# A change to a kernel

A Trainium2 kernel in raw Bass. Each change is traced through the code before it is run; then its result is given, and at the end why.

## The inputs

From the reference program:

~~~python
D_MODEL = 2048
BATCH = 1
SEQ = 256
DEPTH = 1
CHUNK = 64
N_MIXERS = 3
HEAD_DIM = 64
ROPE_THETA = 10000.0
MAX_START_FRAME = 4096
RMS_EPS = 1e-6
SUBLN_EPS = 1e-5
MASK_VALUE = -1e30
SWA_WINDOW = 128
SWA_WINDOW_CHUNKS = SWA_WINDOW // CHUNK
SWA_Q_HEADS = D_MODEL // HEAD_DIM
SWA_KV_HEADS = 8
SWA_GROUP = SWA_Q_HEADS // SWA_KV_HEADS
DIFF_HEADS = D_MODEL // (2 * HEAD_DIM)
DIFF_Q_BLOCK = 128
RWKV_HEAD = 64
RWKV_HEADS = D_MODEL // RWKV_HEAD
RWKV_DECAY_LORA = 96
RWKV_AAA_LORA = 96
RWKV_GATE_LORA = 256
RWKV_LNX_EPS = 64e-5
FFN_HIDDEN = ((8 * D_MODEL // 3 + 255) // 256) * 256
N_SWA_LAYERS = (DEPTH + N_MIXERS - 1) // N_MIXERS
N_DIFF_LAYERS = (DEPTH + N_MIXERS - 2) // N_MIXERS
N_RWKV_LAYERS = DEPTH // N_MIXERS
kernel_name = "hybrid_swa_diff_rwkv7_adaln_sandwich"
~~~

The reference program's inputs, by name, type and shape:

~~~text
x: float32 [1, 256, 2048]
c: float32 [1, 2048]
positions: int32 [1, 256]
mod_w: float32 [1, 2048, 12288]
mod_b: float32 [1, 12288]
norm_g: float32 [1, 4, 2048]
ffn_w_in: float32 [1, 2048, 11264]
ffn_w_out: float32 [1, 5632, 2048]
swa_w_qkv: float32 [1, 2048, 3072]
swa_w_o: float32 [1, 2048, 2048]
swa_sinks: float32 [1, 32]
diff_w_qkv: float32 [0, 2048, 6144]
diff_w_o: float32 [0, 2048, 2048]
diff_lambda: float32 [0, 4, 64]
diff_subln_g: float32 [0, 128]
rwkv_mu: float32 [0, 6, 2048]
rwkv_w_rkv: float32 [0, 3, 2048, 2048]
rwkv_w_o: float32 [0, 2048, 2048]
rwkv_w0: float32 [0, 2048]
rwkv_w1: float32 [0, 2048, 96]
rwkv_w2: float32 [0, 96, 2048]
rwkv_a0: float32 [0, 2048]
rwkv_a1: float32 [0, 2048, 96]
rwkv_a2: float32 [0, 96, 2048]
rwkv_g1: float32 [0, 2048, 256]
rwkv_g2: float32 [0, 256, 2048]
rwkv_k_k: float32 [0, 2048]
rwkv_k_a: float32 [0, 2048]
rwkv_r_k: float32 [0, 32, 64]
rwkv_lnx_g: float32 [0, 2048]
rwkv_lnx_b: float32 [0, 2048]
~~~

## The kernel

This version passes the check below. Parts that the changes do not touch are left out, as marked.

~~~python
from contextlib import ExitStack
import concourse.bass as bass
from concourse import mybir
P = 128
F32 = mybir.dt.float32
F32R = mybir.dt.float32r
I32 = mybir.dt.int32
ACT = mybir.ActivationFunctionType
ALU = mybir.AluOpType
AX = mybir.AxisListType
D = 2048
T = 256
HB = T // P
KT = D // P
N = 512
NB = D // N
HD = 64
HALF = HD // 2
CHUNK = 64
QH = D // HD
KVH = 8
KVW = KVH * HD
F = 5632
FB = F // N
FT = F // P
SCALE = float(HD) ** -0.5
RMS_EPS = 1e-6
WP = 4
WRING = 4
SRING = 2
MHALF = D // 2
MPN = 8
MRING = 4
GRING = 4
GP = 4
G_F1 = 40
G_F2 = G_F1 + 2 * WP * FB
SH_M, SC_M, GT_M, SH_F, SC_F, GT_F = (NB * n for n in range(6))
PI_IN = 3.1415925
TWO_PI = (6.28125, 0.0019350051879882812, 3.0199188e-07)
ROUND = 12582912.0
def after(q, s, n=1):
    return q + (s + n) // 4, (s + n) % 4
def build(nc, x, crow, cT, mod_h, pos, invf, mod_w, modbT, gT, w_qkv, w_o, sinks, w_in, w_out, out):
    with ExitStack() as ctx:
        def sb(name, shape, dt=F32):
            return ctx.enter_context(nc.sbuf_tensor(name, shape, dt))
        def sem(name):
            return ctx.enter_context(nc.semaphore(name))
# ... lines 50 to 68 left out
        stat = sb("stat", [P, 16])
        rstd = sb("rstd", [P, 8])
# ... lines 71 to 76 left out
        ctx.enter_context(nc.sbuf_tensor("arena", [P, 80 * 256], F32))
        def at(name, kb, shape, dt=F32):
            return nc.alloc_sbuf_tensor_at(name, shape, dt, offset=base + int(kb * 1024))
# ... lines 80 to 102 left out
        x1 = at("x1", 48, [P, HB, D])
        grow = at("grow", 64, [P, D])
# ... lines 105 to 111 left out
        ps = ctx.enter_context(nc.psum_tensor("ps", [P, 8, N], F32))
        def gated(b, e):
            k = 16 + 2 * (NB * b + e)
            return guT[:, k:k + 2].rearrange("p k t -> p (k t)")
        w_loaded = [sem(f"w_loaded{s}") for s in range(WRING)]
# ... lines 117 to 127 left out
        id_zero, id_done = sem("id_zero"), sem("id_done")
        silu_c = sem("silu_c")
        setup = sem("setup")
        sines = sem("sines")
        tables = sem("tables")
        xsq, xms, xrs, xn, xt, nT_done = (sem(n) for n in ("xsq", "xms", "xrs", "xn", "xt", "nT_done"))
        a1, hf_done, hhi_done, h_ready = (sem(n) for n in ("a1", "hf_done", "hhi_done", "h_ready"))
        half_done, half_evac = sem("half_done"), sem("half_evac")
        rope_a, rope_b, rope_c = sem("rope_a"), sem("rope_b"), sem("rope_c")
        zeros, v_shift = sem("zeros"), sem("v_shift")
        qk_pe, qT_done, kT_done = sem("qk_pe"), sem("qT_done"), sem("kT_done")
        sc_pe, rmax, m_ready, es_sum, es_done = (
            sem(n) for n in ("sc_pe", "rmax", "m_ready", "es_sum", "es_done"))
        p_exp, den_sum, r_ready, p_act = (
            sem(n) for n in ("p_exp", "den_sum", "r_ready", "p_act"))
        pt_pe, pt_act = sem("pt_pe"), sem("pt_act")
        pv_pe, oThi_done, oT_ready = sem("pv_pe"), sem("oThi_done"), sem("oT_ready")
        vc, diag_done, diag_pe, grow_done = sem("vc"), sem("diag_done"), sem("diag_pe"), sem("grow_done")
        ysq, ychain, yms, yrs, z_done = sem("ysq"), sem("ychain"), sem("yms"), sem("yrs"), sem("z_done")
        x1_done, x1sq, n2_act, n2_dve, n2_pe = (sem(n) for n in ("x1_done", "x1sq", "n2_act", "n2_dve", "n2_pe"))
        hf2, hhi2, h2_ready, h2p_ready, a2 = (sem(n) for n in ("hf2", "hhi2", "h2_ready", "h2p_ready", "a2"))
        f_half, silu_done, gu_done, gu_pe, guT_done = (
            sem(n) for n in ("f_half", "silu_done", "gu_done", "gu_pe", "guT_done"))
        gk_hi, gk_lo = sem("gk_hi"), sem("gk_lo")
        y2_bank, y2sq, y2sum, y2ms, y2rs, y2_step, y2_pool, stored = (
            sem(n) for n in ("y2_bank", "y2sq", "y2sum", "y2ms", "y2rs", "y2_step", "y2_pool", "stored"))
        def vector_of(k):
            return k // MPN + (4 if k < 4 * MPN else 8)
        def done_of(n):
            return MPN * (n - 4 if isinstance(n, int) and n < 8 else n - 8)
        def piece_of(j):
            return 2 * (j // 4) + j % 2, j // 2 % 2
        block = ctx.enter_context(nc.Block())
        @block.sync
        def _(sp):
            def load_w(q, s, src, first=False):
                if not first:
                    for done in (hi_done, lo_done):
                        sp.wait_ge(done, 4 * q + s - 3)
                sp.dma_start(raw[:, s], src).then_inc(w_loaded[s], 16)
            def load_g(n, j):
                p = GP * n + j
                if p >= GRING:
                    sp.wait_ge(g_step, p - GRING + 1)
                sp.dma_start(graw[p % GRING], mod_h[n, j]).then_inc(g_loaded[p % GRING], 16)
            def load_m(n, j):
                if not (isinstance(n, int) and n == 4 and j < 4):
                    sp.wait_ge(acc_step, done_of(n) + j - 3)
                f, half = piece_of(j)
                src = mod_w[bass.ds(4 * (n - 4 if isinstance(n, int) and n < 8 else n - 8) + f, 1), :,
                            half * MHALF:(half + 1) * MHALF]
                sp.dma_start(mraw[:, j % 4], src.rearrange("a p k -> p (a k)")).then_inc(m_loaded[j % 4], 16)
            def block_src(w, r, col):
                return w[bass.ds(col, 1), r].rearrange("a p t n -> p (a t) n")
            sp.dma_start(ccol[:, :], cT).then_inc(c_in, 16)
            sp.dma_start(cb[0:1, :], crow).then_inc(cb_in, 16)
            def load_first_w(g):
                load_w(g // 4, g % 4, block_src(w_qkv, g // 3, (NB, NB + 1, 0)[g % 3]), first=g < 4)
            def load_block(g):
                if g < 24:
                    src = block_src(w_qkv, g % 4, g // 4 - 2)
                elif g < 40:
                    n, k = WO_ORDER[g - 24]
                    src = block_src(w_o, k, n)
                else:
                    src = block_src(w_in, g - 40, 0)
                load_w(g // 4, g % 4, src)
            def load_mods(m, count):
                for k in range(m, m + count):
                    load_m(vector_of(k), k % MPN)
            for j in range(GP):
# ... lines 199 to 265 left out
            load_mods(82, 3)
            sp.wait_ge(oT_ready, 8)
            for b in range(HB):
                sp.dma_start(x1[:, b], x[b * P:(b + 1) * P, :]).then_inc(x1_in, 16)
            load_block(38)
            load_mods(85, 3)
            load_block(39)
            load_mods(88, 4)
            load_block(40)
            load_mods(92, 4)
            load_w(10, 1, block_src(w_in, 1, 0))
            load_w(10, 2, block_src(w_in, 2, 0))
            load_w(10, 3, block_src(w_in, 3, 0))
            def f1_ahead(i, with_mod):
                for u in range(2):
                    for s in range(4):
                        col = FB + i if u == 0 else i + 1
                        load_w(11 + 2 * i + u, s, block_src(w_in, s, col))
                        if with_mod:
                            for j in F_MOD[4 * u + s]:
                                load_m(GT_F - 1 + i, j)
            f1_ahead(0, False)
            with sp.Fori(1, 5) as i:
                f1_ahead(i, True)
            with sp.Fori(5, FB - 1) as i:
                f1_ahead(i, False)
            for s in range(4):
                load_w(11 + 2 * (FB - 1), s, block_src(w_in, s, 2 * FB - 1))
            with sp.Fori(0, FT // 4) as i:
                for s in range(4):
                    src = w_out.rearrange("(k s p) (a n) -> s p k a n", p=P, s=4, n=N)[s][:, bass.ds(i, 1)]
                    load_w(G_F2 // 4 + i, s, src)
            for b in range(HB):
                for e in range(NB):
                    if e < POOL_ADDS[b]:
                        sp.wait_ge(y2_pool, POOL_ADDS[0] * b + e + 1)
                    else:
                        sp.wait_ge(y2_step, 5 * b + NB + e - POOL_ADDS[b] + 1)
                    cs = slice(e * N, (e + 1) * N)
                    sp.dma_start(out[b * P:(b + 1) * P, cs], x1[:, b, cs]).then_inc(stored, 16)
            sp.wait_ge(stored, 16 * NB * HB)
        @block.scalar
        def _(act):
            A = nc.scalar.activation
            def hi(q, s):
                act.wait_ge(w_loaded[s], 16 * (q + 1))
                if not (isinstance(q, int) and 4 * q + s < SRING):
                    act.wait_ge(pe_done, 4 * q + s - 1)
                A(whi[:, s % 2], raw[:, s], ACT.Copy).then_inc(hi_done, 1)
            act.dma_start(mbias[:], modbT).then_inc(g_in, 16)
            for b in range(HB):
                act.dma_start(x0[:, b], x[b * P:(b + 1) * P, :]).then_inc(x_in, 16)
            act.dma_start(gcol[:], gT).then_inc(gain_in, 16)
            for dst, src in ((posi, pos), (freq, invf), (sinkp, sinks)):
                act.dma_start(dst[:], src).then_inc(k_in, 16)
            act.wait_ge(c_in, 16)
            act.wait_ge(cz_zero, 1)
            A(ccz[:, :, 0], ccol[:, :], ACT.Silu).then_inc(silu_c, 1)
            for e in range(NB):
                act.wait_ge(cb_pe, e + 1)
                A(cb[:, e * N:(e + 1) * N], ps[:, e], ACT.Silu).then_inc(silu_c, 1)
            act.wait_ge(x_in, 32)
            for b in range(HB):
                A(nT[:, 8 * b:8 * b + 8].rearrange("p k t -> p (k t)"), x0[:, b], ACT.Square,
                  accum_out=ssq[:, b, 0:1]).then_inc(xsq, 1)
            for b in range(HB):
                act.wait_ge(xrs, b + 1)
                A(x0[:, b], x0[:, b], ACT.Copy, scale=rstd[:, b:b + 1]).then_inc(xn, 1)
            def sums_out(n):
                act.wait_ge(g_step, GP * (n + 1))
                if n >= 2:
                    act.wait_ge(reduced, n - 1)
                sums = gacc if n < 4 else gacc2
                A(sums[:, n % 2], ps[:, 6 + n % 2], ACT.Copy).then_inc(g_evac, 1)
            for b in range(HB):
                for r in range(4):
                    act.wait_ge(xt, 4 * b + r + 1)
                    A(nT[:, 4 * r:4 * r + 4, b * P:(b + 1) * P],
                      ps[:, X_BANKS[4 * b + r]].rearrange("p (k t) -> p k t", t=P), ACT.Copy).then_inc(nT_done, 1)
            def half_ready(sig, count, q, b):
                if b == 0:
                    act.wait_ge(sig, count)
                else:
                    act.wait_ge(pe_done, 4 * q + 4)
            sums_out(0)
            for c in range(4):
                act.wait_ge(hf_done, c + 1)
                A(hThi[:, 4 * c:4 * c + 4], nT[:, 4 * c:4 * c + 4], ACT.Copy).then_inc(hhi_done, 1)
                for g in range(3 * c, 3 * c + 3):
                    hi(g // 4, g % 4)
# ... lines 356 to 361 left out
            for e, dst in enumerate((qs, vr, qs)):
                for b in range(HB):
                    act.wait_ge(half_done if b == 0 else pe_done, e + 1 if b == 0 else 10 + e)
                    if e == 2 and b == 0:
                        act.wait_ge(rope_c, 1)
                    A(dst[:, b], ps[:, 2 * e + b], ACT.Copy).then_inc(half_evac, 1)
                if e == 0:
                    hi(3, 0)
# ... lines 370 to 372 left out
            def keys_of(x, t):
                return CHUNK if x == 0 and t < 2 else P
            def probs(i, x):
                act.wait_ge(m_ready, 2 * i + x + 1)
                for u in range(2):
                    for t in range(4):
                        k = keys_of(x, t)
                        p = A(pS[:, x, u, t, 0:k], ps[:, 2 + 2 * x + u, t * P:t * P + k], ACT.Exp,
                              bias=negm[:, x, u, t:t + 1], scale=SCALE, accum_out=den[:, x, u, t:t + 1])
                p.then_inc(p_exp, 1)
                act.wait_ge(es_sum, 2 * i + x + 1)
                A(esink[:, x], esink[:, x], ACT.Exp).then_inc(es_done, 1)
            def pT_out(i):
                for x in range(2):
                    for u in range(2):
                        act.wait_ge(pt_pe, 4 * i + 2 * x + u + 1)
                        A(pT[:, x, u], ps[:, 2 + 2 * x + u], ACT.Copy).then_inc(pt_act, 1)
            def kT_out():
                for e in range(2):
                    act.wait_ge(qk_pe, e + 1)
                    A(kT[:, 2 * e:2 * e + 2].rearrange("p a t -> p (a t)"), ps[:, 4 + e],
                      ACT.Copy).then_inc(kT_done, 1)
            def qT_out(i):
                for e in range(2):
                    act.wait_ge(qk_pe, 2 * i + e + 3)
                    A(qT[:, :, 2 * e:2 * e + 2].rearrange("p c m q -> p m c q"),
                      ps[:, 2 + e].rearrange("p (m c q) -> p m c q", m=2, c=4), ACT.Copy).then_inc(qT_done, 1)
            def oT_out(i):
                for x in range(2):
                    act.wait_ge(pv_pe, 2 * i + x + 1)
                    A(oThi[:, 4 * i:4 * i + 4, x * P:(x + 1) * P],
                      ps[:, 4 + x].rearrange("p (a t) -> p a t", t=P), ACT.Copy).then_inc(oThi_done, 1)
            def hi_of(g):
                hi(g // 4, g % 4)
            def evac_q(i, b):
                if b == 0:
                    act.wait_ge(rope_c, i + 2)
                half_ready(half_done, i + 4, 3 + i, b)
                A(qs[:, b], ps[:, b], ACT.Copy).then_inc(half_evac, 1)
            hi_of(13)
            for i in range(3):
# ... lines 414 to 435 left out
            def copy_y(w, bank):
                for b in range(HB):
                    if b == 0:
                        act.wait_ge(half_done, 7 + w)
                    else:
                        act.wait_ge(pe_done, (32, 33, 36)[w])
                    A(y[:, b, w * N:(w + 1) * N], ps[:, bank + b], ACT.Copy).then_inc(half_evac, 1)
            def square_y(w):
                for b in range(HB):
                    act.wait_ge(half_evac, 12 + 2 * w + b + 1)
                    if w or b:
                        act.wait_ge(ysq, 2 * w + b)
                    A(junk[:, :], y[:, b, w * N:(w + 1) * N], ACT.Square,
                      accum_out=ssq[:, b, w:w + 1]).then_inc(ysq, 1)
# ... lines 450 to 462 left out
            def grow_evac(rnd, b0, n0):
                for e in range(2):
                    act.wait_ge(diag_pe, n0 + 2 * rnd + e + 1)
                    A(grow[:, bass.ds((2 * rnd + e) * N, N)], ps[:, b0 + e],
                      ACT.Copy).then_inc(grow_done, 1)
            hi_of(32)
            hi_of(33)
# ... lines 470 to 483 left out
            def squares_y3(b):
                half_ready(half_done, 10, 9, b)
                A(y[:, b, 3 * N:], ps[:, b], ACT.Square, accum_out=ssq[:, b, 3:4]).then_inc(ysq, 1)
            def squares_x1(b):
                for e in range(4):
                    cs = slice(e * N, (e + 1) * N)
                    act.wait_ge(x1_done, 4 * b + e + 1)
                    A(y[:, b, cs], x1[:, b, cs], ACT.Square, accum_out=ssq[:, b, e:e + 1]).then_inc(x1sq, 1)
            def h2_hi(*steps):
                for n in steps:
                    b, r = H2_STEPS[n]
                    act.wait_ge(hf2, n + 1)
                    A(hThi[:, 4 * r:4 * r + 4, b * P:(b + 1) * P],
                      hf[:, n % 2].rearrange("p (k t) -> p k t", t=P), ACT.Copy).then_inc(hhi2, 1)
            squares_y3(0)
            squares_x1(0)
# ... lines 500 to 504 left out
            act.wait_ge(yrs, 4)
            A(y[:, 1, 0:D // 2], x1[:, 1, 0:D // 2], ACT.Copy, scale=rstd[:, 3:4]).then_inc(n2_act, 1)
            h2_hi(2, 3, 4, 5)
            hi(10, 2)
            h2_hi(6, 7)
            def f1(i, first, tail):
                q = 10 + 2 * i
                for u in range(2):
                    for s in range(4):
# ... lines 514 to 517 left out
                        if u == 0 and s == 1 and not first:
                            act.wait_ge(gu_pe, 2 * i - 1)
                            A(guT[:, bass.ds(4 * i - 4, 4), 0:P],
                              ps[:, 6].rearrange("p (k t) -> p k t", t=P), ACT.Copy).then_inc(guT_done, 1)
                        if u == 0 and s == 3:
                            if not first:
# ... lines 524 to 529 left out
            def gk(i, s):
                act.wait_ge(pe_done, G_F2 + 4 * i + s - 3)
                if isinstance(i, int) and i == 0 and s == 0:
                    act.wait_ge(guT_done, 2 * (FB - 1))
                A(hThi[:, s], guT[:, bass.ds(4 * i + s, 1)].rearrange("p k t -> p (k t)"),
                  ACT.Copy).then_inc(gk_hi, 1)
            f1(0, True, False)
            with act.Fori(1, FB - 1) as i:
                f1(i, False, False)
            f1(FB - 1, False, True)
            act.wait_ge(gu_pe, 2 * FB - 1)
            A(guT[:, 4 * FB - 4:4 * FB, 0:P], ps[:, 6].rearrange("p (k t) -> p k t", t=P),
              ACT.Copy).then_inc(guT_done, 1)
            q2 = G_F2 // 4
            def f2(i, end=False):
                for s in range(4):
                    if s < 3:
                        gk(i, s + 1)
                        hi(*after(q2 + i, s))
                    elif not end:
                        gk(i + 1, 0)
                        hi(*after(q2 + i, s))
            f2(0)
            with act.Fori(1, FT // 4 - 1) as i:
                f2(i)
            act.wait_ge(guT_done, 2 * FB)
            f2(FT // 4 - 1, end=True)
            for n in range(HB * NB):
                act.wait_ge(y2_bank, n + 1)
                A(guT[:, 2 * n:2 * n + 2].rearrange("p k t -> p (k t)"), ps[:, n], ACT.Square,
                  accum_out=ssq[:, n // NB, n % NB:n % NB + 1]).then_inc(y2sq, 1)
        @block.vector
        def _(dve):
            V = nc.vector
            def lo(q, s):
                dve.wait_ge(hi_done, 4 * q + s + 1)
                for k, done in ((slice(0, 2), lo_half), (slice(2, 4), lo_done)):
                    V.tensor_tensor(wlo[:, s % 2, k], raw[:, s, k], whi[:, s % 2, k].bitcast(F32),
                                    ALU.subtract).then_inc(done, 1)
            def mod(n, j):
                f, half = piece_of(j)
                done = done_of(n)
                dst = modT[:, bass.ds(4 * n + f, 1)]
                dve.wait_ge(m_loaded[j % 4], 16 * (done // 4 + j // 4 + 1))
                if half:
                    dve.wait_ge(acc_step, done + j - 1)
                V.tensor_tensor_reduce(mraw[:, j % 4], mraw[:, j % 4], cb[:, half * MHALF:(half + 1) * MHALF],
                                       1.0, dst if half else mbias[:, bass.ds(4 * n + f, 1)],
                                       ALU.mult, ALU.add, dst).then_inc(acc_step, 1)
            count = [0]
            def link(ins):
                count[0] += 1
                ins.then_inc(setup, 1)
                dve.wait_ge(setup, count[0])
            V.memset(ccz[:, :, :], 0.0).then_inc(cz_zero, 1)
            V.memset(ones[:, :], 1.0)
            V.memset(mhalf[:, :], -0.5).then_inc(consts, 1)
            def lo_of(g):
                lo(g // 4, g % 4)
            def mods(m, count):
                for k in range(m, m + count):
                    mod(vector_of(k), k % MPN)
            dve.wait_ge(g_in, 16)
            dve.wait_ge(silu_c, 5)
            mods(0, 4)
            dve.wait_ge(xsq, 2)
            V.tensor_scalar(stat[:, 12:14], ssq[:, :, 0], 1.0 / D, RMS_EPS, ALU.mult, ALU.add).then_inc(xms, 1)
            def modulate(c):
                ks = slice(4 * c, 4 * c + 4)
                dve.wait_ge(reduced, c + 1)
                V.tensor_tensor(modT[:, ks], ps[:, 6 + c % 2, 0:4], mbias[:, ks], ALU.add).then_inc(mod_added, 1)
                dve.wait_ge(acc_step, MPN * (c + 1))
                V.scalar_tensor_tensor(acol[:, ks], modT[:, KT + 4 * c:KT + 4 * c + 4], 1.0, gcol[:, 0, ks],
                                       ALU.add, ALU.mult).then_inc(a1, 1)
                dve.wait_ge(a1, c + 1)
                dve.wait_ge(mod_added, c + 1)
                for k in range(4 * c, 4 * c + 4):
                    ins = V.tensor_scalar(nT[:, k], nT[:, k], acol[:, k:k + 1], modT[:, k:k + 1],
                                          ALU.mult, ALU.add)
                ins.then_inc(hf_done, 1)
            def h_lo(c):
                dve.wait_ge(hhi_done, c + 1)
                V.tensor_tensor(hTlo[:, 4 * c:4 * c + 4], nT[:, 4 * c:4 * c + 4],
                                hThi[:, 4 * c:4 * c + 4].bitcast(F32), ALU.subtract).then_inc(h_ready, 1)
            def rope_parts(n, half_count, dst):
# ... lines 615 to 617 left out
                V.tensor_tensor(dst.rearrange("p b (h d) -> p b h d", d=HD),
                                qs[:].rearrange("p b (h d) -> p b h d", d=HD),
                                ropeC[:].unsqueeze(2).broadcast_to([P, HB, 8, HD]), ALU.mult).then_inc(rope_a, 1)
                for a, b in ((0, HALF), (HALF, 0)):
                    V.tensor_tensor(t4[:, :, :, a:a + HALF], x4[:, :, :, b:b + HALF],
                                    ropeS[:, :, a:a + HALF].unsqueeze(2).broadcast_to([P, HB, 8, HALF]),
                                    ALU.mult).then_inc(rope_b, 1)
                yield
                dve.wait_ge(rope_a, n + 1)
                dve.wait_ge(rope_b, 2 * n + 2)
                V.tensor_tensor(dst, dst, rtmp[:], ALU.add).then_inc(rope_c, 1)
                yield
            mods(4, 4)
            dve.wait_ge(nT_done, 8)
            dve.wait_ge(gain_in, 16)
            for c in range(4):
# ... lines 634 to 661 left out
                if c == 1:
                    dve.wait_ge(sines, 2)
                    V.tensor_copy(ropeC[:, :, HALF:], ropeC[:, :, 0:HALF])
                    V.tensor_scalar(ropeS[:, :, 0:HALF], ropeS[:, :, HALF:], -1.0, None,
                                    ALU.mult).then_inc(tables, 1)
            dve.wait_ge(h_ready, 4)
            V.memset(pS[:, 0, :, 0:2, CHUNK:], 0.0).then_inc(zeros, 1)
# ... lines 669 to 675 left out
            def max_and_sinks(i, x):
# ... lines 677 to 690 left out
                V.tensor_tensor(esink[:, x].rearrange("p u t -> p (u t)"),
                                negm[:, x].rearrange("p u t -> p (u t)"),
                                sinkp[:, 16 * i + 8 * x:16 * i + 8 * x + 8], ALU.add).then_inc(es_sum, 1)
            def denominator(i, u):
                dve.wait_ge(p_exp, 2 * i + u + 1)
                dve.wait_ge(es_done, 2 * i + u + 1)
                V.tensor_tensor(den[:, u], den[:, u], esink[:, u], ALU.add).then_inc(den_sum, 1)
                dve.wait_ge(den_sum, 2 * i + u + 1)
                V.reciprocal(den[:, u], den[:, u]).then_inc(r_ready, 1)
            def oT_lo(i):
                for x in range(2):
                    dve.wait_ge(oThi_done, 2 * i + x + 1)
                    hi4 = oThi[:, 4 * i:4 * i + 4, x * P:(x + 1) * P]
                    V.tensor_tensor(oTlo[:, 4 * i:4 * i + 4, x * P:(x + 1) * P],
                                    ps[:, 4 + x].rearrange("p (a t) -> p a t", t=P), hi4.bitcast(F32),
                                    ALU.subtract).then_inc(oT_ready, 1)
            def gate_mod(c):
                bank = (6, 7, 6, 0)[c]
                cols = slice(2 * KT + 4 * c, 2 * KT + 4 * c + 4)
                dve.wait_ge(reduced, 5 + c)
                V.tensor_tensor(modT[:, cols], ps[:, bank, 0:4], mbias[:, cols], ALU.add).then_inc(mod_added, 1)
            def rope_q(i):
                turned = rope_parts(1 + i, 2 * (3 + i), qr[:])
                next(turned)
                next(turned)
# ... lines 716 to 786 left out
            dve.wait_ge(mod_added, 8)
            V.tensor_tensor(vcol[:, :], modT[:, 2 * KT:3 * KT], gcol[:, 1], ALU.mult).then_inc(vc, 1)
            mods(75, 3)
            lo_of(33)
# ... lines 791 to 796 left out
            mods(88, 4)
            def gate(cols, count):
                dve.wait_ge(grow_done, count)
                V.tensor_tensor(y[:, :, cols], y[:, :, cols],
                                grow[:, cols].unsqueeze(1).broadcast_to([P, HB, cols.stop - cols.start]),
                                ALU.mult).then_inc(z_done, 1)
            def z_last(b):
                dve.wait_ge(ysq, 7 + b)
                V.tensor_tensor(y[:, b, 3 * N:], ps[:, b], grow[:, 3 * N:], ALU.mult).then_inc(z_done, 1)
            def norm_y(b):
                dve.wait_ge(ysq, 7 + b)
                V.tensor_scalar(stat[:, 6 + b:7 + b], ssq[:, b, 3:4], 1.0 / D, stat[:, 4 + b:5 + b], ALU.mult,
                                ALU.add).then_inc(yms, 1)
            def residual(b):
                dve.wait_ge(z_done, 3 + b)
                dve.wait_ge(yrs, 2 * b + 1)
                for e in range(4):
                    cs = slice(e * N, (e + 1) * N)
                    V.scalar_tensor_tensor(x1[:, b, cs], y[:, b, cs], rstd[:, b:b + 1], x1[:, b, cs], ALU.mult,
                                           ALU.add).then_inc(x1_done, 1)
                if b == 1:
                    lo(10, 1)
                dve.wait_ge(x1sq, 4 * b + 4)
                V.tensor_reduce(stat[:, b:b + 1], ssq[:, b], AX.X, ALU.add).then_inc(ychain, 1)
                dve.wait_ge(ychain, 3 + b)
                V.tensor_scalar(stat[:, 8 + b:9 + b], stat[:, b:b + 1], 1.0 / D, RMS_EPS, ALU.mult,
                                ALU.add).then_inc(yms, 1)
            def norm_x1(b, e):
                dve.wait_ge(yrs, 2 * b + 2)
                cs = slice(e * D // 2, (e + 1) * D // 2)
                V.tensor_scalar(y[:, b, cs], x1[:, b, cs], rstd[:, 2 + b:3 + b], None, ALU.mult).then_inc(n2_dve, 1)
            def h2_mod(*steps):
                for n in steps:
                    b, r = H2_STEPS[n]
                    dve.wait_ge(n2_pe, 4 * b + r + 1)
                    if n >= 2:
                        dve.wait_ge(h2p_ready if n % 2 else h2_ready, n // 2)
                    for t in range(4):
                        k = 4 * r + t
# ... lines 836 to 840 left out
            def h2_lo(n):
                b, r = H2_STEPS[n]
                dve.wait_ge(hhi2, n + 1)
                V.tensor_tensor(hTlo[:, 4 * r:4 * r + 4, b * P:(b + 1) * P],
                                hf[:, n % 2].rearrange("p (k t) -> p k t", t=P),
                                hThi[:, 4 * r:4 * r + 4, b * P:(b + 1) * P].bitcast(F32),
                                ALU.subtract).then_inc(h2_ready, 1)
# ... lines 848 to 854 left out
            gate(slice(2 * N, 3 * N), 4)
            V.tensor_reduce(stat[:, 12:14], ssq[:, :, 0:3], AX.X, ALU.add).then_inc(ychain, 1)
            dve.wait_ge(ychain, 1)
            V.tensor_scalar(stat[:, 4:6], stat[:, 12:14], 1.0 / D, RMS_EPS, ALU.mult, ALU.add).then_inc(ychain, 1)
            dve.wait_ge(ychain, 2)
            lo(9, 3)
            dve.wait_ge(acc_step, MPN * 12)
            V.scalar_tensor_tensor(acol[:, :], modT[:, 4 * KT:5 * KT], 1.0, gcol[:, 2], ALU.add,
                                   ALU.mult).then_inc(a2, 1)
            dve.wait_ge(x1_in, 32)
            dve.wait_ge(a2, 1)
# ... lines 866 to 886 left out
            def f1(i, first, with_mod, tail):
# ... lines 888 to 901 left out
                for b in range(HB):
                    if b == 0:
                        dve.wait_ge(f_half, 2 * i + 2)
                    else:
                        dve.wait_ge(pe_done, 4 * (q + 1) + 4)
                    dve.wait_ge(silu_done, 2 * i + b + 1)
                    V.tensor_tensor(gu[:, b], sg[:, b], ps[:, 2 + b], ALU.mult).then_inc(gu_done, 1)
            def gk_low(i, s):
                dve.wait_ge(gk_hi, 4 * i + s + 1)
                V.tensor_tensor(hTlo[:, s], guT[:, bass.ds(4 * i + s, 1)].rearrange("p k t -> p (k t)"),
                                hThi[:, s].bitcast(F32), ALU.subtract).then_inc(gk_lo, 1)
            f1(0, True, False, False)
            for i in range(1, 5):
                f1(i, False, True, False)
            dve.wait_ge(acc_step, MPN * 16)
            dve.wait_ge(diag_done, 2)
            V.tensor_tensor(vcol[:, :], modT[:, 5 * KT:6 * KT], gcol[:, 3], ALU.mult).then_inc(vc, 1)
            with dve.Fori(5, FB - 1) as i:
                f1(i, False, False, False)
            f1(FB - 1, False, False, True)
            dve.wait_ge(gu_pe, 2 * FB)
            V.tensor_copy(guT[:, 4 * FB - 4:4 * FB, P:2 * P],
                          ps[:, 7].rearrange("p (k t) -> p k t", t=P)).then_inc(guT_done, 1)
            q2 = G_F2 // 4
            def f2(i, end=False):
                for s in range(4):
                    if s < 3:
                        gk_low(i, s + 1)
                        lo(*after(q2 + i, s))
                    elif not end:
                        gk_low(i + 1, 0)
                        lo(*after(q2 + i, s))
            f2(0)
            with dve.Fori(1, FT // 4 - 1) as i:
                f2(i)
            f2(FT // 4 - 1, end=True)
            for b in range(HB):
                dve.wait_ge(y2sq, NB * (b + 1))
                V.tensor_reduce(stat[:, 2 + b:3 + b], ssq[:, b], AX.X, ALU.add).then_inc(y2sum, 1)
                dve.wait_ge(y2sum, b + 1)
                V.tensor_scalar(stat[:, 10 + b:11 + b], stat[:, 2 + b:3 + b], 1.0 / D, RMS_EPS, ALU.mult,
                                ALU.add).then_inc(y2ms, 1)
                dve.wait_ge(y2rs, b + 1)
                for e in range(NB):
                    V.scalar_tensor_tensor(gated(b, e), ps[:, NB * b + e], rstd[:, 4 + b:5 + b],
                                           grow[:, e * N:(e + 1) * N], ALU.mult, ALU.mult).then_inc(y2_step, 1)
                for e in range(POOL_ADDS[b], NB):
                    cs = slice(e * N, (e + 1) * N)
                    dve.wait_ge(y2_step, 5 * b + e + 1)
                    V.tensor_tensor(x1[:, b, cs], x1[:, b, cs], gated(b, e), ALU.add).then_inc(y2_step, 1)
        @block.gpsimd
        def _(pool):
            G = nc.gpsimd
            def inv_root(dst, src, done):
                G.tensor_tensor(dst, src, mhalf[:, :], ALU.pow).then_inc(done, 1)
            G.memset(ident[:, :], 0.0).then_inc(id_zero, 1)
            pool.wait_ge(id_zero, 1)
            G.affine_select(out=ident[:, :], in_=ident[:, :], compare_op=ALU.not_equal, fill=1.0, base=0,
                            pattern=[[-1, P]], channel_multiplier=1).then_inc(id_done, 1)
            pool.wait_ge(consts, 1)
            pool.wait_ge(xms, 1)
            for b in range(HB):
                inv_root(rstd[:, b:b + 1], stat[:, 12 + b:13 + b], xrs)
            def diagonals(dst, rnd):
                G.tensor_tensor(dst[:], ident[:].unsqueeze(1).broadcast_to([P, 8, P]),
                                vcol[:, bass.ds(8 * rnd, 8)].unsqueeze(2).broadcast_to([P, 8, P]),
                                ALU.mult).then_inc(diag_done, 1)
            def normalise(i, x):
                pool.wait_ge(r_ready, 2 * i + x + 1)
                for u in range(2):
                    G.tensor_tensor(pS[:, x, u], pS[:, x, u], den[:, x, u].unsqueeze(2).broadcast_to([P, 4, P]),
                                    ALU.mult).then_inc(p_act, 1)
            def load_gate(p):
                if p < 18:
                    pool.wait_ge(g_step, (14, 16)[p - 16])
                else:
                    pool.wait_ge(g_step, p - 1)
                pool.dma_start(graw[(1, 3)[p % 2]], mod_h[p // GP, p % GP]).then_inc(gate_loaded[p % 2], 16)
            load_gate(16)
            load_gate(17)
# ... lines 982 to 1002 left out
            normalise(3, 1)
            pool.wait_ge(vc, 1)
            diagonals(diag1, 0)
            pool.wait_ge(diag_pe, 2)
            diagonals(diag1, 1)
            def rstds(n):
                pool.wait_ge(yms, n + 1)
                dst, src = n % 2 * 2 + n // 2, 6 + n % 2 * 2 + n // 2
                inv_root(rstd[:, dst:dst + 1], stat[:, src:src + 1], yrs)
            def h2_lo(n):
                b, r = H2_STEPS[n]
                pool.wait_ge(hhi2, n + 1)
                G.tensor_tensor(hTlo[:, 4 * r:4 * r + 4, b * P:(b + 1) * P],
                                hf[:, n % 2].rearrange("p (k t) -> p k t", t=P),
                                hThi[:, 4 * r:4 * r + 4, b * P:(b + 1) * P].bitcast(F32),
                                ALU.subtract).then_inc(h2p_ready, 1)
            rstds(0)
            rstds(1)
            rstds(2)
            h2_lo(1)
            rstds(3)
            h2_lo(3)
            h2_lo(5)
            h2_lo(7)
            pool.wait_ge(lo_done, 4 * (10 + 2 * (FB - 1)) + 4)
            pool.wait_ge(vc, 2)
            diagonals(diag3, 0)
            pool.wait_ge(diag_pe, 6)
            diagonals(diag3, 1)
            for b in range(HB):
                pool.wait_ge(y2ms, b + 1)
                inv_root(rstd[:, 4 + b:5 + b], stat[:, 10 + b:11 + b], y2rs)
                for e in range(POOL_ADDS[b]):
                    cs = slice(e * N, (e + 1) * N)
                    pool.wait_ge(y2_step, 5 * b + e + 1)
                    G.tensor_tensor(x1[:, b, cs], x1[:, b, cs], gated(b, e), ALU.add).then_inc(y2_pool, 1)
        @block.tensor
        def _(pe):
            mm = nc.tensor.matmul
            def split_ready(q, s, part):
                if part == 0:
                    pe.wait_ge(hi_done, 4 * q + s + 1)
                    pe.wait_ge(lo_half, 4 * q + s + 1)
                else:
                    pe.wait_ge(lo_done, 4 * q + s + 1)
            def three(dst, hi, lo, s, n, start, stop):
                mm(dst, hi, whi[:, s % 2, n], start=start, stop=False)
                mm(dst, hi, wlo[:, s % 2, n], start=False, stop=False)
                return mm(dst, lo, whi[:, s % 2, n], start=False, stop=stop)
            def project(q, s, hT, lT, bank, half_sig, bank_free=None, slot=None, halves=(0, 1)):
                r = s if slot is None else slot
                for b in halves:
                    if s == 0 and bank_free is not None:
                        pe.wait_ge(bank_free[0], bank_free[1] + b)
                    for t in range(WP):
                        if b == halves[0] and t % 2 == 0:
                            split_ready(q, r, t // 2)
                        k = WP * s + t
                        last = three(ps[:, bank + b], hT[:, k, b * P:(b + 1) * P], lT[:, k, b * P:(b + 1) * P],
                                     r, t, k == 0, k == KT - 1)
# ... lines 1063 to 1066 left out
            def turn(dst, src):
                return nc.tensor.transpose(dst, src, ident[:, :])
            def sums(n, js):
                for j in js:
                    p = GP * n + j
                    pe.wait_ge(g_loaded[p % GRING], 16 * (p // GRING + 1))
                    if n >= 2 and j == 0:
                        pe.wait_ge(mod_added, n - 1)
                    for t in range(4):
                        last = mm(ps[32 * t:32 * t + 32, 6 + n % 2], ccz[:, 4 * j + t],
                                  graw[p % GRING][:, t * N:(t + 1) * N], start=j == 0, stop=j == GP - 1)
                    last.then_inc(g_step, 1)
            def columns(n, bank=None):
                pe.wait_ge(g_evac, n + 1)
                if bank is None:
                    bank = 6 + n % 2
                else:
                    pe.wait_ge(half_evac, 11)
                acc = gacc if n < 4 else gacc2
                for f in range(4):
                    last = mm(ps[:, bank, f:f + 1], acc[:, n % 2, f * P:(f + 1) * P], ones[:, 0:1],
                              start=True, stop=True)
                last.then_inc(reduced, 1)
            def gate_sums(p):
                n, j = p // GP, p % GP
                pe.wait_ge(gate_loaded[p % 2], 16 * ((p - 16) // 2 + 1))
                if j == 0:
                    pe.wait_ge(mod_added, (3, 4, 5, 6)[n - 4])
                for t in range(4):
                    last = mm(ps[32 * t:32 * t + 32, 6 + n % 2], ccz[:, 4 * j + t],
                              graw[(1, 3)[p % 2]][:, t * N:(t + 1) * N], start=j == 0, stop=j == GP - 1)
                last.then_inc(g_step, 1)
# ... lines 1099 to 1128 left out
            def p_turn(i):
                for x in range(2):
                    for u in range(2):
                        pe.wait_ge(p_act, 4 * i + 2 * x + u + 1)
                        for t in range(4):
                            last = turn(ps[:, 2 + 2 * x + u, t * P:(t + 1) * P], pS[:, x, u, t])
                        last.then_inc(pt_pe, 1)
            def k_turn():
                pe.wait_ge(rope_c, 1)
                pe.wait_ge(half_evac, 6)
                for i in range(4):
                    for b in range(HB):
                        last = turn(ps[:, 4 + i // 2, (2 * (i % 2) + b) * P:(2 * (i % 2) + b + 1) * P],
                                    kr[:, b, i * P:(i + 1) * P])
                    if i % 2:
                        last.then_inc(qk_pe, 1)
            def q_turn(i):
                pe.wait_ge(rope_c, i + 2)
                if i:
                    pe.wait_ge(pt_act, 4 * i - 2)
                for pr in range(4):
                    for b in range(HB):
                        last = turn(ps[:, 2 + pr // 2, (2 * (pr % 2) + b) * P:(2 * (pr % 2) + b + 1) * P],
                                    qr[:, b, pr * P:(pr + 1) * P])
                    if pr % 2:
                        last.then_inc(qk_pe, 1)
# ... lines 1155 to 1187 left out
            def q_block(g, halves=(0, 1)):
                i = g // 4 - 3
                project(g // 4, g % 4, hThi, hTlo, 0, half_done, (half_evac, 1 if i == 0 else 5 + 2 * i),
                        halves=halves)
            def o_block(g, halves=(0, 1)):
                n, k = WO_ORDER[g - 24]
                pe.wait_ge(oT_ready, 2 * k + 2)
                bank = (6, 0, 2, 0)[n]
                if n < 2 and k == 0:
                    pe.wait_ge(mod_added, 7 + n)
                free = ((g_evac, 7), (half_evac, 11), (pt_act, 13), (half_evac, 15))[n]
                project(g // 4, k, oThi, oTlo, bank, half_done, free, slot=g % 4, halves=halves)
# ... lines 1200 to 1270 left out
            def spread(src, rnd, bank, n0):
                pe.wait_ge(diag_done, n0 // 2 + rnd + 1)
                for e in range(2):
                    for k in range(4):
                        t = mm(ps[:, bank + e, k * P:(k + 1) * P], ones[:, :], src[:, 4 * e + k],
                               start=True, stop=True)
                    t.then_inc(diag_pe, 1)
# ... lines 1278 to 1289 left out
            def norm_turn(b):
                for r in range(4):
# ... lines 1292 to 1298 left out
                    if b == 1 and bank in H2_BANKS[0:4]:
                        pe.wait_ge(hf2, H2_STEPS.index((0, H2_BANKS.index(bank))) + 1)
                    for t in range(4):
                        k = 4 * r + t
# ... lines 1303 to 1307 left out
            def gu_turn(i):
                for b in range(HB):
                    pe.wait_ge(gu_done, 2 * (i - 1) + b + 1)
                    for t in range(4):
                        last = turn(ps[:, 6 + b, t * P:(t + 1) * P], gu[:, b, t * P:(t + 1) * P])
                    last.then_inc(gu_pe, 1)
            def f1(i, first, with_mod, tail):
                q = 10 + 2 * i
                if first:
                    for pair in ((0, 1), (2,), (3,)):
                        for b in range(HB):
                            if b == 1 and pair == (0, 1):
                                norm_turn(1)
                            for s in pair:
                                n = H2_STEPS.index((b, s))
                                pe.wait_ge(h2p_ready if n % 2 else h2_ready, n // 2 + 1)
                                project(q, s, hThi, hTlo, 0, f_half, halves=(b,))
                else:
# ... lines 1326 to 1343 left out
            def f2(i, first, end):
                def hidden_ready(s):
                    pe.wait_ge(gk_hi, 4 * i + s + 1)
                    pe.wait_ge(gk_lo, 4 * i + s + 1)
                def part(s, b):
                    tok = slice(b * P, (b + 1) * P)
                    for n in range(NB):
                        if b == 0 and n % 2 == 0:
                            split_ready(G_F2 // 4 + i, s, n // 2)
                        if first and s == 0 and b == 0 and n == 0:
                            pe.wait_ge(silu_done, 2 * FB)
                        if first and s == 0 and b == 0 and n == 2:
                            pe.wait_ge(gu_done, 2 * FB)
                        if first and s == 0 and b == 1 and n == 0:
                            pe.wait_ge(grow_done, 8)
                        if first and s == 0 and b == 1 and n == 2:
                            pe.wait_ge(guT_done, 2 * FB)
                        last = three(ps[:, 4 * b + n], hThi[:, s, tok], hTlo[:, s, tok], s, n,
                                     first and s == 0, end and s == 3)
                        if end and s == 3:
                            last.then_inc(y2_bank, 1)
                    return last
                for s in range(4):
                    hidden_ready(s)
                    for b in range(HB):
                        last = part(s, b)
                    if not (end and s == 3):
                        last.then_inc(pe_done, 1)
            f2(0, True, False)
            with pe.Fori(1, FT // 4 - 1) as i:
                f2(i, False, False)
            f2(FT // 4 - 1, False, True)
SETUP_ANGLES = 17
WO_ORDER = [(0, 0), (0, 1), (1, 0), (1, 1), (0, 2), (1, 2), (2, 0), (0, 3), (1, 3)]
WO_ORDER += [(2, 1), (2, 2), (2, 3), (3, 0), (3, 1), (3, 2), (3, 3)]
POOL_ADDS = (3, 2)
X_BANKS = (0, 1, 2, 3, 4, 5, 0, 1)
F_MOD = [(0, 1), (2,), (3,), (4, 5), (6,), (7,), (), ()]
H2_STEPS = [(0, 0), (0, 1), (1, 0), (1, 1), (0, 2), (1, 2), (0, 3), (1, 3)]
H2_BANKS = [4, 5, 6, 7, 2, 3, 4, 5]
def kernel(**inputs):
    import numpy as np
    import concourse.bacc as bacc
    from concourse import mybir as mb
    from concourse.bass_utils import run_bass_kernel_spmd as run
    def cols(a):
        return np.ascontiguousarray(a.reshape(-1, P).T)
    def blocks(w):
        a = np.asarray(w)[0]
        a = a.reshape(KT // WP, WP, P, a.shape[1] // N, N).transpose(3, 0, 2, 1, 4)
        return np.ascontiguousarray(a)
    x = np.ascontiguousarray(inputs["x"])[0]
    gains = np.stack([cols(inputs["norm_g"][0, n]) for n in range(4)], axis=1)
    power = np.arange(0, HD, 2, dtype=np.float32) / np.float32(HD)
    invf = (np.float32(1.0) / np.power(np.float32(10000.0), power)).astype(np.float32)
    heads = np.arange(QH).reshape(4, 2, 4).transpose(0, 2, 1).reshape(-1)
    rows = (heads[:, None] * HD + np.arange(HD)).reshape(-1)
    sinks = np.asarray(inputs["swa_sinks"])[0].reshape(4, 2, 2, 2).transpose(3, 0, 1, 2)
    sinks = np.broadcast_to(sinks[:, None, :, None, :, None], (2, CHUNK, 4, 2, 2, 2, 2)).reshape(P, 2 * QH)
    w_qkv = np.array(inputs["swa_w_qkv"])
# ... lines 1404 to 1425 left out
    for name, a in arrays.items():
        feed[f"in_{name}"] = a
        args.append(nc.dram_tensor(f"in_{name}", a.shape, mb.dt.from_np(a.dtype), kind="ExternalInput").ap())
    args.append(nc.dram_tensor("out_0", (T, D), mb.dt.float32, kind="ExternalOutput").ap())
# ... lines 1430 to 1433 left out
~~~

## The check

Each version is built for the chip and then run in the instruction-level simulator with its race detector on. The run must end, and the outputs must be finite and agree with the reference within bounds. A version can fail by a data race, a semaphore race, a deadlock, NaN or inf, wrong values, a read of memory that it has not written, or a refusal by the build. The simulator fills memory that was never written with NaN and refuses most reads of bytes that still belong to an earlier tile.

## Change 1, to the kernel above

~~~diff
--- before.py
+++ after.py
@@ -149,8 +149,8 @@
         f_half, silu_done, gu_done, gu_pe, guT_done = (
             sem(n) for n in ("f_half", "silu_done", "gu_done", "gu_pe", "guT_done"))
         gk_hi, gk_lo = sem("gk_hi"), sem("gk_lo")
-        y2_bank, y2sq, y2sum, y2ms, y2rs, y2_step, y2_pool, stored = (
-            sem(n) for n in ("y2_bank", "y2sq", "y2sum", "y2ms", "y2rs", "y2_step", "y2_pool", "stored"))
+        y2_bank, y2sq, y2sum, y2ms, y2rs, y2_step, y2_pool, y2_gated, y2_scaled, stored = (
+            sem(n) for n in ("y2_bank", "y2sq", "y2sum", "y2ms", "y2rs", "y2_step", "y2_pool", "y2_gated", "y2_scaled", "stored"))
         def vector_of(k):
             return k // MPN + (4 if k < 4 * MPN else 8)
         def done_of(n):
@@ -295,14 +295,11 @@
                 for s in range(4):
                     src = w_out.rearrange("(k s p) (a n) -> s p k a n", p=P, s=4, n=N)[s][:, bass.ds(i, 1)]
                     load_w(G_F2 // 4 + i, s, src)
-            for b in range(HB):
-                for e in range(NB):
-                    if e < POOL_ADDS[b]:
-                        sp.wait_ge(y2_pool, POOL_ADDS[0] * b + e + 1)
-                    else:
-                        sp.wait_ge(y2_step, 5 * b + NB + e - POOL_ADDS[b] + 1)
-                    cs = slice(e * N, (e + 1) * N)
-                    sp.dma_start(out[b * P:(b + 1) * P, cs], x1[:, b, cs]).then_inc(stored, 16)
+            for b, e, done, count in ((0, 0, y2_step, 1), (0, 1, y2_step, 2), (0, 3, y2_pool, 1), (0, 2, y2_step, 3),
+                                      (1, 0, y2_step, 4), (1, 3, y2_pool, 2), (1, 1, y2_step, 5), (1, 2, y2_step, 6)):
+                sp.wait_ge(done, count)
+                cs = slice(e * N, (e + 1) * N)
+                sp.dma_start(out[b * P:(b + 1) * P, cs], x1[:, b, cs]).then_inc(stored, 16)
             sp.wait_ge(stored, 16 * NB * HB)
         @block.scalar
         def _(act):
@@ -558,6 +555,10 @@
                 act.wait_ge(y2_bank, n + 1)
                 A(guT[:, 2 * n:2 * n + 2].rearrange("p k t -> p (k t)"), ps[:, n], ACT.Square,
                   accum_out=ssq[:, n // NB, n % NB:n % NB + 1]).then_inc(y2sq, 1)
+            for b in range(HB):
+                act.wait_ge(y2rs, b + 1)
+                act.wait_ge(y2_gated, GATED_ORDER.index((b, 3)) + 1)
+                A(gated(b, 3), gated(b, 3), ACT.Copy, scale=rstd[:, 4 + b:5 + b]).then_inc(y2_scaled, 1)
         @block.vector
         def _(dve):
             V = nc.vector
@@ -935,20 +936,35 @@
             with dve.Fori(1, FT // 4 - 1) as i:
                 f2(i)
             f2(FT // 4 - 1, end=True)
-            for b in range(HB):
+            def gated_y2(b, *es):
+                for e in es:
+                    dve.wait_ge(y2_bank, NB * b + e + 1)
+                    V.tensor_tensor(gated(b, e), ps[:, NB * b + e], grow[:, e * N:(e + 1) * N],
+                                    ALU.mult).then_inc(y2_gated, 1)
+            def mean_y2(b):
                 dve.wait_ge(y2sq, NB * (b + 1))
                 V.tensor_reduce(stat[:, 2 + b:3 + b], ssq[:, b], AX.X, ALU.add).then_inc(y2sum, 1)
                 dve.wait_ge(y2sum, b + 1)
                 V.tensor_scalar(stat[:, 10 + b:11 + b], stat[:, 2 + b:3 + b], 1.0 / D, RMS_EPS, ALU.mult,
                                 ALU.add).then_inc(y2ms, 1)
+            def out_y2(b, e):
+                cs = slice(e * N, (e + 1) * N)
                 dve.wait_ge(y2rs, b + 1)
-                for e in range(NB):
-                    V.scalar_tensor_tensor(gated(b, e), ps[:, NB * b + e], rstd[:, 4 + b:5 + b],
-                                           grow[:, e * N:(e + 1) * N], ALU.mult, ALU.mult).then_inc(y2_step, 1)
-                for e in range(POOL_ADDS[b], NB):
-                    cs = slice(e * N, (e + 1) * N)
-                    dve.wait_ge(y2_step, 5 * b + e + 1)
-                    V.tensor_tensor(x1[:, b, cs], x1[:, b, cs], gated(b, e), ALU.add).then_inc(y2_step, 1)
+                dve.wait_ge(y2_gated, GATED_ORDER.index((b, e)) + 1)
+                V.scalar_tensor_tensor(x1[:, b, cs], gated(b, e), rstd[:, 4 + b:5 + b], x1[:, b, cs], ALU.mult,
+                                       ALU.add).then_inc(y2_step, 1)
+            gated_y2(0, 0, 1, 2, 3)
+            mean_y2(0)
+            gated_y2(1, 0)
+            out_y2(0, 0)
+            gated_y2(1, 1)
+            out_y2(0, 1)
+            mean_y2(1)
+            gated_y2(1, 3, 2)
+            out_y2(0, 2)
+            out_y2(1, 0)
+            out_y2(1, 1)
+            out_y2(1, 2)
         @block.gpsimd
         def _(pool):
             G = nc.gpsimd
@@ -1029,13 +1045,16 @@
             diagonals(diag3, 0)
             pool.wait_ge(diag_pe, 6)
             diagonals(diag3, 1)
-            for b in range(HB):
-                pool.wait_ge(y2ms, b + 1)
-                inv_root(rstd[:, 4 + b:5 + b], stat[:, 10 + b:11 + b], y2rs)
-                for e in range(POOL_ADDS[b]):
-                    cs = slice(e * N, (e + 1) * N)
-                    pool.wait_ge(y2_step, 5 * b + e + 1)
-                    G.tensor_tensor(x1[:, b, cs], x1[:, b, cs], gated(b, e), ALU.add).then_inc(y2_pool, 1)
+            def out_y2(b, e):
+                cs = slice(e * N, (e + 1) * N)
+                pool.wait_ge(y2_scaled, b + 1)
+                G.tensor_tensor(x1[:, b, cs], x1[:, b, cs], gated(b, e), ALU.add).then_inc(y2_pool, 1)
+            pool.wait_ge(y2ms, 1)
+            inv_root(rstd[:, 4:5], stat[:, 10:11], y2rs)
+            pool.wait_ge(y2ms, 2)
+            inv_root(rstd[:, 5:6], stat[:, 11:12], y2rs)
+            out_y2(0, 3)
+            out_y2(1, 3)
         @block.tensor
         def _(pe):
             mm = nc.tensor.matmul
@@ -1376,7 +1395,7 @@
 SETUP_ANGLES = 17
 WO_ORDER = [(0, 0), (0, 1), (1, 0), (1, 1), (0, 2), (1, 2), (2, 0), (0, 3), (1, 3)]
 WO_ORDER += [(2, 1), (2, 2), (2, 3), (3, 0), (3, 1), (3, 2), (3, 3)]
-POOL_ADDS = (3, 2)
+GATED_ORDER = [(0, 0), (0, 1), (0, 2), (0, 3), (1, 0), (1, 1), (1, 3), (1, 2)]
 X_BANKS = (0, 1, 2, 3, 4, 5, 0, 1)
 F_MOD = [(0, 1), (2,), (3,), (4, 5), (6,), (7,), (), ()]
 H2_STEPS = [(0, 0), (0, 1), (1, 0), (1, 1), (0, 2), (1, 2), (0, 3), (1, 3)]
~~~

### Trace

1. The hunks, in order.
- Semaphores: `y2_gated` and `y2_scaled` are added.
- Sync tail: eight stores of `x1[:, b, cs]` in a fixed order, waiting on `y2_step` 1..6 or `y2_pool` 1..2.
- Scalar tail: for each b, an in-place Copy of `gated(b, 3)` scaled by `rstd[:, 4 + b]`. It waits on `y2rs` and `y2_gated` and increments `y2_scaled`.
- Vector tail: `gated_y2` reads `ps[:, 4b+e]` and `grow` and writes `gated(b, e)` after `y2_bank`. `mean_y2` keeps the old reduce. `out_y2` folds `rstd` and the add into `x1`.
- Pool tail: both `inv_root` calls first, then two adds for e = 3 after `y2_scaled`.
- `POOL_ADDS` is replaced by `GATED_ORDER`.

2. Is any use of `POOL_ADDS` left? Its printed uses were in the sync, vector and pool tails, and all three are replaced. `GATED_ORDER` is a module constant, defined before `build` runs.

3. Does `GATED_ORDER` match the increments? The calls are (0,0..3), (1,0), (1,1), then `gated_y2(1, 3, 2)`, which gives (1,3) and (1,2). Counts 1..8 follow the list exactly. Index+1 is 4 for (0,3), 7 for (1,3) and 8 for (1,2). Only VectorE increments `y2_gated`.

4. Counts on `y2_step`, now incremented only by vector `out_y2`: (0,0)=1, (0,1)=2, (0,2)=3, (1,0)=4, (1,1)=5, (1,2)=6. The sync tuples pair the same blocks with the same counts. `y2_pool` gives (0,3)=1 and (1,3)=2, also as listed. Eight stores bring `stored` to 128 = 16·4·2. Each store is tied to its own writer's count.

5. Deadlock? The chain runs as follows.
- ScalarE's eight Squares need only `y2_bank`.
- `mean_y2(0)` needs `y2sq` 4 and gives `y2ms` 1. Pool then gives `y2rs` 1.
- `out_y2(0,0)` and `out_y2(0,1)` need `y2rs` 1, which pool issues before it waits on `y2ms` 2.
- `mean_y2(1)` needs `y2sq` 8, reached before ScalarE's new waits begin, and leads to `y2rs` 2.
- ScalarE's b=1 Copy needs `y2_gated` 7, issued after `mean_y2(1)` with only a `y2_bank` wait.
- Pool's adds come last and nothing on VectorE waits for them.
No cycle forms.

6. Values. The old result was x1 + (ps·rstd)·grow; the new one is x1 + (ps·grow)·rstd. For e<3, `scalar_tensor_tensor(x1, gated, rstd, x1, mult, add)` forms it. For e=3, ScalarE scales and pool adds. All eight blocks are covered once, differing only in rounding.

7. Operands. `tensor_tensor` takes one PSUM input and one SBUF input, which respects the one-PSUM-input limit. Pool touches only `x1` and `guT` in SBUF. The Copy has a [128,1] pointer scale. All start at partition 0, so no quadrant mismatch arises.

8. `rstd[:, 4+b]` is written by pool's `inv_root`. Its readers on VectorE and ScalarE both wait on `y2rs` ≥ b+1. `stat[:, 10+b]` is read by pool after `y2ms` ≥ b+1. The same-engine read of `gated(b, e)` in vector `out_y2` is covered by the `y2_gated` wait. The in-place Copy is covered by `y2_gated`, and pool's read by `y2_scaled`.

9. The SBUF bytes of `gated(b, e)`: k = 16 + 2(4b+e), so 16..31 of `guT`. The Squares dump into `guT[:, 2n:2n+2]`, k = 0..15, which is disjoint. Earlier readers of rows 16..31 are `gk` and `gk_low` at row 4i+s, trips i = 4..7. TensorE waits `gk_hi` and `gk_lo` ≥ 44 at i=10, s=3, before any `y2_bank` increment. So `dve.wait_ge(y2_bank, 1)` stands behind those reads, and the write-after-read is ordered.

10. `grow` is read earlier than before. TensorE waits on `grow_done` ≥ 8 at `first and s == 0 and b == 1 and n == 0`, long before the matmuls that raise `y2_bank`. The first `gated_y2` inherits that order through `y2_bank`. The calls that make those eight increments are left out; the printed wait value is what the order rests on.

11. Which waits went with the removed vector block? Before, each PSUM read `ps[:, NB * b + e]` on VectorE came after `dve.wait_ge(y2sq, NB * (b + 1))` and `dve.wait_ge(y2rs, b + 1)`. ScalarE had therefore finished reading banks 4b..4b+3. Now `gated_y2` stands before `mean_y2` and waits only on `dve.wait_ge(y2_bank, NB * b + e + 1)`.

12. Does anything else keep the two readers of one bank apart? ScalarE runs `act.wait_ge(y2_bank, n + 1)` and then the Square of `ps[:, n]`. By hand:
- n=0: both engines are released by `y2_bank` = 1 and both read bank 0, partitions 0..127.
- n=1, 2, 3: the same with values 2, 3, 4. VectorE's first `y2sq` wait comes only after all four reads.
- n=4, 5: VectorE has seen `y2sq` ≥ 4, which covers banks 0..3 only. `y2rs` 1 derives from the same count. Squares of banks 4 and 5 stay unordered.
- n=7, 6: these follow `mean_y2(1)` with `y2sq` ≥ 8 and are ordered.
ScalarE's Squares wait on no `y2_gated` count, so no order exists in the other direction either. Banks 0..5 have a ScalarE read and a VectorE read with nothing between them.

13. Is read against read a fault? The Trainium skill, "PSUM — Partial Sum Buffer", states that two engines on the same bank and quadrant at once raise `PSUM_COLLISION`, reads against reads included. It reports the ScalarE-read with VectorE-read pairing failing on every measured execute, with colliding readers mostly getting wrong data. Its rule is to guard by bank and quadrant with a semaphore. Banks 0..5 break that rule across all four quadrants.

14. TensorE against the new reads: `y2_bank` is attached to the last matmul into `ps[:, 4 * b + n]`, and the skill states matmuls complete in program order. After count n+1, TensorE writes only later banks, and the printed tensor block ends with that trip. No TensorE conflict follows.

15. Weighing. Counts, liveness, operand legality, values and SBUF ordering all close. The one open fault is the unordered pair on PSUM. It is met first at bank 0, where the Square of `ps[:, 0]` and `gated_y2(0, 0)` are released by the same increment. The lack of order holds on every schedule, since no semaphore links the two reads. The remaining doubt is whether the race detector counts two reads of one bank as a conflict; the Trainium skill does not say. The check names PSUM bank conflicts among data races, so the forecast is a data race on bank 0 between ScalarE and VectorE.

Verdict before the run: it fails with a data race (chance of passing: 17 in 100).

### Result

The version failed with a data race.

~~~text
PsumBankConflict: PSUM bank conflict (core 0): Activation READ(ps) and the earlier DVE READ(ps) both use PSUM bank 0, partitions 0-31, and nothing orders them: the earlier instruction is DVE instruction #868 and engine Activation is only synchronized with DVE instructions through #866.
Prior Instruction I-2748 : DVE TensorTensor wait:S[y2_bank]>=1 out=[dt.float32@guT_80_set+4096:[[11264, 128], [1, 512]]] in=[dt.float32@ps_set:[[4096, 128], [1, 512]], dt.float32@grow_76_set:[[2048, 128], [1, 512]]] op=AluOpType.mult  update:S[y2_gated]++1
Current Instruction I-1527 : ACT Activation wait:S[y2_bank]>=1 out=[dt.float32@guT_80_set:[[11264, 128], [1, 512]], dt.float32@ssq_set:[[8, 128], [1, 1]]] in=[dt.float32@ps_set:[[4096, 128], [1, 512]], 0, 1, 0] func=ActivationFunctionType.Square  update:S[y2sq]++1
~~~

## Trying a fix

Step 12 found this at n=0: I-2748, DVE #868, is `gated_y2(0, 0)` and I-1527 is ScalarE's Square, both released by `y2_bank` 1 on bank 0; Activation has synchronized with DVE only through #866. Waiting on `y2sq` instead orders every bank.

~~~diff
--- before.py
+++ after.py
@@ -939,5 +939,5 @@
             def gated_y2(b, *es):
                 for e in es:
-                    dve.wait_ge(y2_bank, NB * b + e + 1)
+                    dve.wait_ge(y2sq, NB * b + e + 1)
                     V.tensor_tensor(gated(b, e), ps[:, NB * b + e], grow[:, e * N:(e + 1) * N],
                                     ALU.mult).then_inc(y2_gated, 1)
~~~

The Squares raise `y2sq` in bank order, so count 4b+e+1 puts the Square of that bank before VectorE's read. It also carries the `y2_bank` order from TensorE. No cycle arises, since the Squares wait only on `y2_bank` and the scaled Copies follow all eight. The counts for (1,3) and (1,2), 8 and 7, are already reached after `mean_y2(1)`. A hidden fault in the new tail remains possible, but its SBUF accesses trace as ordered. Chance of passing: 93 in 100.

The patched version passed the check.

The run passed, which confirms that the per-bank `y2sq` wait is accepted and that the check finds no second fault behind the first; the patched version was not run on a chip. The patch cures the fault for banks 0 to 5. It gives up the overlap of VectorE's read of a bank with ScalarE's Square of the same bank, while the rest of the change stands.

## Why change 1 failed

The rule comes from the Trainium skill, "PSUM — Partial Sum Buffer": two engines may not use one bank and quadrant at once, even read against read. Before the change, `dve.wait_ge(y2sq, NB * (b + 1))` stood ahead of VectorE's bank reads. By that page a chip would be harmed whenever the two reads overlap: status 1004 and mostly wrong read data (not run).

The trace in hindsight. Steps 11 to 13 decided it: the removed wait, the walk over the banks and the read-against-read rule. Two sentences of the trace need correction, and neither touches the cause. Step 15 says that the check names PSUM bank conflicts among data races; the printed check lists a data race and does not mention PSUM banks, so the class of the failure was a forecast. Step 7 says that pool touches only `x1` and `guT`; its `inv_root` calls also touch `rstd`, `stat` and `mhalf`, and it still has no PSUM operand.

The doubt in step 15 is settled: the detector does count two reads of one bank by different engines. The unordered reads of banks 1..5 are not named in the message; the wait in the patched version covers them too. Step 10 rested partly on left-out `grow_evac` calls and said so; the first message does not test it, and the patched version passed with that order unchanged in substance.

To carry over. When a PSUM read is moved earlier and made to wait only on the matmul's semaphore, check whether another engine reads the same bank on that same signal. Accesses by two different engines to one bank and quadrant, reads or writes, need an order between them, by a semaphore directly or through a chain of waits.
